# A change to a kernel

A Trainium2 kernel in Tile. Each change is traced through the code before it is run; then its result is given, and at the end why.

## The inputs

From the reference program:

~~~python
D_MODEL = 1024
BATCH = 1
SEQ = 1024
DEPTH = 2
GRID_W = 64
CTX_LEN = 256
N_MOD = 6
EPS = 1e-6
ROPE_THETA = 10000.0
BLOCK = 128
CONV_DIM = 512
MLA_HEADS = 8
MLA_Q_LORA = 256
MLA_KV_LORA = 128
MLA_NOPE = 64
MLA_ROPE = 32
MLA_V = 64
SWA_HEADS = 16
SWA_KV_HEADS = 4
SWA_HEAD_DIM = 64
WINDOW = 128
N_EXPERTS = 16
EC_CAPACITY = 2
D_FF_EXPERT = 1024
AB_SPLITS = [CONV_DIM, 2 * CONV_DIM, 3 * CONV_DIM, 3 * CONV_DIM + MLA_Q_LORA, 3 * CONV_DIM + MLA_Q_LORA + MLA_KV_LORA]
AB_IN = 3 * CONV_DIM + MLA_Q_LORA + MLA_KV_LORA + MLA_ROPE
AB_OUT = CONV_DIM + MLA_HEADS * MLA_V
SWA_QKV = (SWA_HEADS + 2 * SWA_KV_HEADS) * SWA_HEAD_DIM
N_EVEN = (DEPTH + 1) // 2
N_ODD = DEPTH // 2
kernel_name = "hybrid_dit_conv_mla_swa_ecmoe"
_drawn_inputs = setup_inputs
def setup_inputs(seed: int = 0) -> dict:
    key = jax.random.key(seed)
    ks = jax.random.split(key, 32)
    nrm = jax.random.normal
    D, F, E = D_MODEL, D_FF_EXPERT, N_EXPERTS
    f32 = jnp.float32
    return {
        "x": nrm(ks[0], (BATCH, SEQ, D), f32),
        "c": nrm(ks[1], (BATCH, D), f32),
        "ctx": nrm(ks[2], (BATCH, CTX_LEN, D), f32),
        "c_ctx": nrm(ks[3], (D,), f32),
        "mod_w": nrm(ks[4], (DEPTH, D, N_MOD * D), f32) * (0.5 * D ** -0.5),
        "mod_b": nrm(ks[5], (DEPTH, N_MOD * D), f32) * 0.01,
        "norm1_g": 1.0 + 0.01 * nrm(ks[6], (DEPTH, D), f32),
        "norm2_g": 1.0 + 0.01 * nrm(ks[7], (DEPTH, D), f32),
        "ab_w_in": nrm(ks[8], (N_EVEN, D, AB_IN), f32) * D ** -0.5,
        "conv_w": nrm(ks[9], (N_EVEN, 3, CONV_DIM), f32) * 3 ** -0.5,
        "conv_b": nrm(ks[10], (N_EVEN, CONV_DIM), f32) * 0.01,
        "mla_q_norm_g": 1.0 + 0.01 * nrm(ks[11], (N_EVEN, MLA_Q_LORA), f32),
        "mla_w_uq": nrm(ks[12], (N_EVEN, MLA_Q_LORA, MLA_HEADS * (MLA_NOPE + MLA_ROPE)), f32) * MLA_Q_LORA ** -0.5,
        "mla_kv_norm_g": 1.0 + 0.01 * nrm(ks[13], (N_EVEN, MLA_KV_LORA), f32),
        "mla_w_ukv": nrm(ks[14], (N_EVEN, MLA_KV_LORA, MLA_HEADS * (MLA_NOPE + MLA_V)), f32) * MLA_KV_LORA ** -0.5,
        "ab_w_out": nrm(ks[15], (N_EVEN, AB_OUT, D), f32) * AB_OUT ** -0.5,
        "swa_w_qkv": nrm(ks[16], (N_ODD, D, SWA_QKV), f32) * D ** -0.5,
        "swa_sink": nrm(ks[17], (N_ODD, SWA_HEADS), f32) * 0.5,
        "swa_w_out": nrm(ks[18], (N_ODD, SWA_HEADS * SWA_HEAD_DIM, D), f32) * (SWA_HEADS * SWA_HEAD_DIM) ** -0.5,
        "router_w": nrm(ks[19], (DEPTH, D, E), f32) * D ** -0.5,
        "exp_w_gate": nrm(ks[20], (DEPTH, E, D, F), f32) * D ** -0.5,
        "exp_w_up": nrm(ks[21], (DEPTH, E, D, F), f32) * D ** -0.5,
        "exp_w_down": nrm(ks[22], (DEPTH, E, F, D), f32) * F ** -0.5,
        "final_g": 1.0 + 0.01 * nrm(ks[23], (D,), f32),
    }
def setup_inputs(seed=0):
    import zlib
    import numpy as np
    out = dict(_drawn_inputs(seed))
    spreads = {}
    factors = {'ctx': 8.452,
     'mod_b': 4.027,
     'norm1_g': 22.716,
     'norm2_g': 64.0,
     'conv_b': 200.0,
     'mla_q_norm_g': 200.0,
     'mla_w_uq': 10.469,
     'mla_kv_norm_g': 200.0,
     'swa_sink': 8.0,
     'final_g': 200.0,
     'c_ctx': 3.152,
     'mla_w_ukv': 3.641,
     'swa_w_qkv': 2.741,
     'swa_w_out': 2.749}
    for name, (base, spread) in spreads.items():
        noise = np.random.default_rng([zlib.crc32(name.encode()), seed]).standard_normal(out[name].shape)
        drawn = base * np.exp(spread * noise) if base else spread * noise
        out[name] = __import__('jax').numpy.asarray(drawn.astype(out[name].dtype))
    for name, factor in factors.items():
        out[name] = (out[name] * factor).astype(out[name].dtype)
    return out
~~~

## The kernel

This version passes the check below. Parts that the changes do not touch are left out, as marked.

~~~python
import numpy as np
from functools import partial
from contextlib import ExitStack, contextmanager, nullcontext
import concourse.bass as bass
from concourse import mybir
from concourse._compat import with_exitstack
from concourse.masks import make_identity
F32 = mybir.dt.float32
QUEUES = {mybir.EngineType.PE, mybir.EngineType.Activation, mybir.EngineType.DVE, mybir.EngineType.Pool, mybir.EngineType.SP}
F32R = mybir.dt.float32r
BF16 = mybir.dt.bfloat16
I32 = mybir.dt.int32
# ... lines 13 to 18 left out
D = 1024
NX = 1024
NC = 256
NT = NX + NC
TC = NC // 128
TX = NX // 128
TT = NT // 128
# ... lines 26 to 30 left out
E = 16
# ... lines 32 to 80 left out
def hybrid_block_kernel(ctx, tc, A, out, dbg=None, upto=99):
# ... lines 82 to 136 left out
    def rstd_steps(pool_, ss, n, dim, tag, out=None):
# ... lines 138 to 145 left out
        for _ in range(3):
# ... lines 147 to 159 left out
    def rstd(*args):
        g = rstd_steps(*args)
        while True:
            try:
                next(g)
# ... lines 165 to 174 left out
    def scale_rows(pool_, l, s, i, g):
        t = mod_bcast(pool_, l, s, i, f"A{i}_{s}")
# ... lines 177 to 197 left out
    class Ahead:
# ... lines 199 to 206 left out
        def load(self):
            self.raw = [self.read(ring.tile([128, 2, D]), c) for c in range(3)]
            self.first = [ring.tile([128, 2, D], F32R) for _ in range(2)]
# ... lines 210 to 213 left out
        def last(self, W):
            self.raw.append(self.read(W.split.tile([128, 2, D], F32, tag="wl", bufs=4, name="raw3"), 3))
# ... lines 216 to 219 left out
    class Part:
# ... lines 221 to 244 left out
        def units(self):
# ... lines 246 to 254 left out
            return [(partial(load, k), partial(use, k)) for k in range(8)]
    class Row:
# ... lines 257 to 288 left out
        def units(self):
            return [(partial(self.load, k), partial(self.use, k)) for k in range(0, 8, 2)] + [(None, self.sum)]
    class Lent:
        def __init__(self, raw):
            self.tiles = {"modacc0": raw[:, 0], "modbr": raw[:, 1, :512]}
        def tile(self, shape, dtype, tag, **_):
            return self.tiles[tag]
    def modulations(parts, rows, ahead, late=0):
        a, b = [[u for x in xs for u in x.units()] for xs in (parts, rows)]
        for i in reversed([i for i, (load, _) in enumerate(b) if not load] if late else []):
            b.insert(i + late, b.pop(i))
        todo = sorted([((i + 0.5) / len(x), i, u) for x in (a, b) for i, u in enumerate(x)], key=lambda t: t[0])
        todo = [u for _, _, u in todo]
        loads = [load for load, _ in todo if load]
# ... lines 303 to 312 left out
    def steps(gen, n):
        for _ in range(n):
            next(gen, None)
    def transposes8(src, n=8):
        outs = []
        for b in range(0, n, 4):
# ... lines 319 to 321 left out
            outs.append(p)
        return outs
    def layer0_conv(hp, wp, cp):
        hT = [[hp.tile([128, 8, 256], F32R, name=f"hT{g}_{i}") for i in range(2)] for g in range(5)]
# ... lines 326 to 333 left out
        class Group:
# ... lines 335 to 369 left out
            def parts(self, b, other=pool):
                todo = []
                for i in range(2):
# ... lines 373 to 377 left out
                    todo.append((other if i else dve, hi, lo, p, sc, sh))
# ... lines 379 to 402 left out
        def aside():
            while between and next(between[0], 0) == 0:
# ... lines 405 to 448 left out
        between.append(groups[1].norm())
# ... lines 450 to 454 left out
        between.append(groups[2].norm())
# ... lines 456 to 459 left out
        for j in range(4):
# ... lines 461 to 468 left out
            def proj(f, g):
# ... lines 470 to 473 left out
                if j or g > 1:
                    calls[0] += 1
                    if calls[0] % 13 % 2 == 0:
                        next(rest, None)
# ... lines 478 to 486 left out
            for g in range(5):
# ... lines 488 to 490 left out
                def ahead(bs):
# ... lines 492 to 498 left out
                    if j == 0 and g < 2:
                        y = groups[g + 3]
                        y.sq(bs[0] // 2)
                        if bs[0]:
                            between.append(y.norm())
# ... lines 504 to 534 left out
    def latents(lp, hT, w, rest, kvT, kT, latT):
# ... lines 536 to 592 left out
        for g in range(5):
# ... lines 594 to 597 left out
            if g:
                steps(routers, 1)
# ... lines 600 to 605 left out
            if g == 0:
# ... lines 607 to 611 left out
                routers = load_routers("B", 0, (0, 1), scratch)
        return raws, lats[3:]
    def layer0_mixer():
# ... lines 615 to 632 left out
        with sbuf("l0a") as ap_, sbuf("l0t") as tp:
            V = [ap_.tile([128, 8, 2, 64], F32R, name=f"V{t}") for t in range(TT)]
            wk = [ap_.tile([128, 512], F32R, name=f"wk{i}") for i in range(2)]
            kT.append([ap_.tile([96, NT], F32R, name=f"kT1_{i}") for i in range(2)])
            qT = {}
            class Head:
                ops = {}
                def K(self, h, j, tag):
# ... lines 641 to 645 left out
                    if j in (0, 2, 4):
# ... lines 647 to 651 left out
                        ops.append((kh[:64, c0:c0 + n], kl[:64, c0:c0 + n], o))
                    if j in (1, 3, 4):
                        t0 = {1: 0, 3: 4, 4: 8}[j]
                        n = min(4, TT - t0)
# ... lines 656 to 659 left out
                        ops.append((qT[h][0][:, ts], qT[h][1][:, ts], p[:96, o0:o0 + n * 128]))
# ... lines 661 to 667 left out
            with sbuf("l0q") as qp:
# ... lines 669 to 687 left out
                def values(t):
# ... lines 689 to 692 left out
                    hilo(V[t][:, :, 0, :], V[t][:, :, 1, :], pv)
# ... lines 694 to 730 left out
                for t in range(2, TT):
# ... lines 732 to 734 left out
                    if t + 3 < TT:
# ... lines 736 to 740 left out
            if "q0" in dbg:
                for t in range(TT):
# ... lines 743 to 748 left out
            with sbuf("l0b") as bp, psum("l0s", S=(2, 2), M=(1, 1), T=(2, 1), O=(1, 1)):
                class Pair:
                    def __init__(self, h, g):
                        self.h, self.g = h, g
                        self.mxm = bp.tile([128, 2], F32, tag="mx", bufs=4, name="mx")
                        self.sm = [bp.tile([128, 3], F32, tag="sm", bufs=8, name="sm") for _ in range(2)]
# ... lines 755 to 790 left out
                    def T(self, u, c):
# ... lines 792 to 794 left out
                        n = min(4, TT - b0)
# ... lines 796 to 814 left out
                    def AV(self, i, nb=TT):
                        for b in range(2 * i, 2 * i + 2):
                            v = V[b][:, self.h].rearrange("p i d -> p (i d)")
# ... lines 818 to 862 left out
                steps_ = 8 + max(k for _, k in MLA_ORDER)
                few, pairs = {}, {}
                for step in range(steps_):
# ... lines 866 to 870 left out
                    for name, late in MLA_ORDER:
# ... lines 872 to 874 left out
                        stem, _, i = name.partition("@")
# ... lines 876 to 889 left out
    class Weights:
        def __init__(self, l, ring, split):
# ... lines 892 to 895 left out
            for e in range(E):
                for n in range(2):
                    for c in range(2):
                        for w in ("exp_w_gate", "exp_w_up"):
                            self.todo.append(A[w][l, e, c * 512:(c + 1) * 512, n * 512:(n + 1) * 512])
                for c in range(4):
                    cs = slice(c * 256, (c + 1) * 256)
                    w = A["exp_w_down"][l, e]
                    self.todo.append(w[cs, :] if e < E - 1 else w[:, cs])
        def load(self, n=1):
            for src in self.todo[:n]:
                raw = self.tile([128, src.shape[0] // 128, src.shape[1]])
                sp.dma_start(raw, src.rearrange("(k p) f -> p k f", p=128))
                self.raw.append(raw)
# ... lines 910 to 918 left out
        def convert(self, n, eng=None):
            for _ in range(n):
                self.ready.append(self.parts(self.raw.pop(0), eng))
# ... lines 922 to 927 left out
    class OutWeights:
# ... lines 929 to 936 left out
        def load(self, n):
            for c in range(len(self.raw), n):
                raw = self.pool.tile([128, 2, D], F32, tag="raw", bufs=self.bufs, name="raw")
                sp.dma_start(raw, self.w_dram[c * 256:(c + 1) * 256, :].rearrange("(k p) f -> p k f", p=128))
                self.raw.append(raw)
# ... lines 942 to 949 left out
    class Out:
        def __init__(self, l, w_out, res_x, res_c, h2x_, acc_x_, W, wp, yp):
# ... lines 952 to 961 left out
            if l == 0:
                self.pad()
        def pad(self):
            l, wp = self.l, self.wp
            for s in self.aff:
                r = self.router[s] = wp.tile([128, 8, 32], F32, tag=("rpair", "rP1")[s], name="rP")
                dve.memset(r[:, :, E:], 0.0)
                dve.tensor_copy(r[:, :, :E], router[l, s][0])
        def weights(self, c):
            h_, l_ = self.w_out.parts(c, self.W)
            self.wh.append(h_)
            self.wl.append(l_)
# ... lines 974 to 977 left out
        def scale_load(self, s):
            self.ng = self.wp.tile([128, D], F32, tag="h2", bufs=2, name="ng2")
            load_bcast(self.ng, A["norm2_g"], self.l * D, D)
            for i, n in ((4, "A2"), (3, "B2")):
                r = self.wp.tile([128, D], F32, tag=n, name=n)
                sp.dma_start(r, mod_row(self.l, s, i).partition_broadcast(128))
                self.mods[s].append(r)
# ... lines 985 to 987 left out
    class OutTile:
# ... lines 989 to 1005 left out
        def M(self, n, ks):
            o, ns = self.o, slice(n * 512, (n + 1) * 512)
            if 0 in ks:
# ... lines 1009 to 1012 left out
            for k in ks:
# ... lines 1014 to 1041 left out
                pool.tensor_tensor(self.h, self.h, self.o.mods[self.s][i], op=op)
        def store(self):
            sp.dma_start(self.o.h2(self.t), self.h)
        def T(self, b):
            self.pt[b] = bank("B", "pxT")
            for j in range(4):
                pe.transpose(self.pt[b][:, j * 128:(j + 1) * 128], self.x[:, (b * 4 + j) * 128:(b * 4 + j + 1) * 128], ident)
        def copy(self, b):
            if b == 0:
                self.xT = self.wp.tile([128, 8, 128], F32, tag="xT", bufs=1, name="xT")
            act.copy(self.xT[:, b * 4:b * 4 + 4, :], self.pt[b].rearrange("p (k t) -> p k t", t=128))
        def R(self):
            p = bank("B", "plT")
            for k in range(8):
                q = k % 4 * 32
                pe.matmul(p[q:q + 32, :128], self.o.router[self.s][:, k], self.xT[:, k], start=k < 4, stop=k >= 4)
            self.lT = self.wp.tile([128, 128], F32, tag="rb", bufs=2, name="lT")
            act.copy(self.lT, p[:, :128])
        def F(self):
            lg = self.o.lg
            if self.s not in lg:
                lg[self.s] = bank("C", "lg")
            self.lg = lg[self.s][:, self.i * E:(self.i + 1) * E]
            pe.matmul(self.lg, self.lT, fold, start=True, stop=True)
        def soft(self):
            a = self.o.aff[self.s][:, self.i, :]
            m, d = [(rp if self.s else self.wp).tile([128, 1], F32, tag=t, bufs=2, name=t) for t in ("rm", "rd")]
            dve.scalar_tensor_tensor(a, self.lg, self.o.rr[self.s][:, self.i:self.i + 1], router[self.o.l, self.s][1],
                                     op0=ALU.mult, op1=ALU.add)
            dve.tensor_reduce(m, a, axis=AX.X, op=ALU.max, negate=True)
            self.s_ = a, m, d
            if not self.s:
                self.soft_rest()
        def soft_rest(self):
            a, m, d = self.s_
            act.activation(a, a, AF.Exp, bias=m, accum_out=d)
            dve.reciprocal(d, d)
            dve.tensor_scalar(a, a, d, None, op0=ALU.mult)
    def mixer_out(l, w_out, res_x, res_c, h2x_, acc_x_, routed, W):
        with sbuf("ow", side="right" if l else None) as wp, psum("owp", A=(4, 1), B=(2, 1), C=(2, 1)), tc.manual_schedule(engines=QUEUES):
            ys = ExitStack()
            o = Out(l, w_out, res_x, res_c, h2x_, acc_x_, W, wp, [w_out.yp, ys.enter_context(sbuf("owy2"))] if l else [wp])
            tiles = [OutTile(o, t) for t in list(range(TC, TT)) + ([0, 1] if l == 0 else [])]
            o.first = tiles[0]
# ... lines 1086 to 1091 stand in the diff
            def take(g, n):
                for _ in range(n):
                    next(g, None)
            if l:
                tiles[0].yh, tiles[0].yl = w_out.y
                tiles[0].load_x()
                o.gate(0)
                tiles[1].load_y()
            else:
                tiles[0].load_y(w_out.yT)
                w_out.last(W)
                tiles[1].load_y()
# ... lines 1104 to 1110 stand in the diff
            if l == 0:
                tiles[0].hi()
                tiles[0].lo()
            for c in range(1, 4):
                o.weights(c)
            def steps(j):
                x, y, z = tiles[j], tiles[j - 1] if j else None, tiles[j + 1] if j + 1 < len(tiles) else None
                if j + 2 < len(tiles):
                    tiles[j + 2].load_y()
                if y:
                    y.xn(1)
                    y.keep()
                    y.sq(1)
                if z:
                    z.load_x()
                    if z.s not in o.mods:
                        o.gate(z.s)
                m0, m1 = x.M(0, range(8)), x.M(1, range(8))
                if j == 0:
                    z.hi()
                    z.lo()
# ... lines 1132 to 1141 stand in the diff
                    x.copy(0)
                    return
                for _ in range(9):
                    next(m0)
                    yield
                y.T(1)
# ... lines 1148 to 1153 stand in the diff
                y.R()
                yield
                if z:
                    z.hi()
                if not y.s:
                    if j == 1:
                        o.scale(0)
                    y.mul()
                for _ in range(4):
                    next(m0)
                    yield
                y.F()
                if not y.s:
                    y.soft()
                yield from m0
                x.xn(0)
                x.sq(0)
                for _ in range(9):
                    next(m1)
                    yield
                x.T(0)
                x.copy(0)
                if z:
                    z.lo()
                if not y.s:
                    y.add()
                    y.store()
                    if x.s:
                        o.scale_load(1)
                yield from m1
            def last(y):
                y.xn(1)
                y.keep()
                y.sq(1)
                y.T(1)
                if not y.s:
                    y.norm()
                y.copy(1)
                y.R()
                y.F()
                if not y.s:
                    y.soft()
                yield
                if not y.s:
# ... lines 1198 to 1204 left out
            if l == 0:
                rest = steps(8)
                take(rest, 20)
                def more():
# ... lines 1209 to 1212 left out
                    yield from last(tiles[9])
            else:
# ... lines 1215 to 1217 left out
                rest = last(tiles[7])
                next(rest)
                def more():
                    yield from rest
                    for _ in range(2):
# ... lines 1223 to 1226 left out
            for _ in route_x(wp, o.aff[0], l, tk, routed):
                next(fill, None)
# ... lines 1229 to 1232 left out
            if l == 0:
                W.convert(1)
                W.load(2)
                for y in tiles[8:]:
                    y.norm()
                o.scale(1)
                for y in tiles[8:]:
# ... lines 1240 to 1242 left out
                for y in tiles[8:]:
                    y.soft()
                def soft():
                    for y in tiles[8:]:
# ... lines 1247 to 1254 left out
    def load_routers(tag, l, ss, scratch):
# ... lines 1256 to 1270 left out
        for s, c, sh in cs:
# ... lines 1272 to 1275 left out
            router[l, s].append(rb)
# ... lines 1277 to 1308 left out
    def route_x(wp, aff, l, tk, routed):
# ... lines 1310 to 1313 left out
        work = [wp.tile([128, 128], F32, tag="rwork", bufs=2, name="work") for _ in range(2)]
# ... lines 1315 to 1412 left out
    class Last:
# ... lines 1414 to 1419 left out
        def put(self, c, p, gv, g2, y):
            cs = slice(c * 256, (c + 1) * 256)
            y = y[:, cs]
            dve.scalar_tensor_tensor(y, p, gv, g2[:, cs], op0=ALU.mult, op1=ALU.mult)
            hilo(self.yh[:, cs], self.yl[:, cs], y)
# ... lines 1425 to 1438 left out
    def moe(l, h2x_, acc_x_, routed, W, gates2, extra, last, early=None, then=None, finish=None, lent=[]):
        gi, gv, xgs = {}, {}, {}
        XG, XH, HH, YO = CFG[l]
        with sbuf("moe") as mp, psum("mop", A=(4, 1), B=(2, 1), C=(2, 1)):
# ... lines 1443 to 1451 left out
            def prep(e):
                xg = xgs.pop(e)
                xh = mp.tile([128, 8, 128], F32R, tag="xh", bufs=XH, name="xh")
                xl = mp.tile([128, 8, 128], F32R, tag="xl", bufs=XH, name="xl")
                for b, p in enumerate(transposes8(xg)):
                    bs = slice(b * 4, b * 4 + 4)
                    hilo(xh[:, bs, :], xl[:, bs, :], p.rearrange("p (k t) -> p k t", t=128))
                return xh, xl
# ... lines 1460 to 1464 left out
            def prep_ctx(cx):
                cT = mp.tile([128, 8, 128], F32, tag="cT", bufs=1, name="cT")
                for b, p in enumerate(transposes8(cx)):
                    act.copy(cT[:, b * 4:b * 4 + 4, :], p.rearrange("p (k t) -> p k t", t=128))
                return cT
# ... lines 1470 to 1475 left out
            with tc.manual_schedule(engines=QUEUES):
# ... lines 1477 to 1482 left out
                xT = prep(0)
# ... lines 1484 to 1486 left out
            def expert(e, xT, cT):
                look_up(e + (5 if l else 3))
                gather(e + 2)
                if e == 1:
                    next(early, None)
                xh, xl = xT
                es = slice((e % 4) * 32, (e % 4) * 32 + 32)
                hh, hl, late, pgu, sil, pcg = [], [], [], {}, {}, {}
                if l == 0:
                    chT = mp.tile([128, 8, 32], F32, tag="chT", bufs=2, name="chT")
                    if e % 4 == 3 and e + 1 < E or e == 0:
                        cx = gather_ctx(e + 1 if e else 0)
                def products(n, c):
# ... lines 1500 to 1507 left out
                        k = c * 4 + j
                        pe.matmul(pg, xh[:, k], gl[:, j], start=k == 0, stop=False)
                        pe.matmul(pg, xh[:, k], gh[:, j], start=False, stop=False)
                        pe.matmul(pu, xh[:, k], ul[:, j], start=k == 0, stop=False)
                        pe.matmul(pu, xh[:, k], uh[:, j], start=False, stop=False)
                        pe.matmul(pg, xl[:, k], gh[:, j], start=False, stop=k == 7)
                        pe.matmul(pu, xl[:, k], uh[:, j], start=False, stop=k == 7)
                    late.append((n, c, gr, ur))
                    if c:
                        sil[n] = mp.tile([128, 512], F32, tag="sil", bufs=2, name="sil")
                        act.activation(sil[n], pg, AF.Silu)
                        dve.tensor_tensor(sil[n], sil[n], pu, op=ALU.mult)
                def turn(n):
                    (p,) = transposes8(sil[n], 4)
                    hh.append(mp.tile([128, 4, 128], F32R, tag="hh", bufs=HH, name="hh"))
                    hl.append(mp.tile([128, 4, 128], F32R, tag="hl", bufs=HH, name="hl"))
                    hilo(hh[n], hl[n], p.rearrange("p (k t) -> p k t", t=128))
                def ctx_products():
                    for n, c, *raw in late:
                        for j in range(4):
                            k = c * 4 + j
                            for q in range(4):
                                pe.matmul(pcg[n][q * 32:q * 32 + 32, :], cT[:, k, es],
                                          raw[q // 2][:, j, (q % 2) * 256:(q % 2) * 256 + 256], start=k == 0, stop=k == 7)
                        if c:
                            csl[n] = mp.tile([64, 256], F32, tag="csl", bufs=2, name="csl")
                            cuc = mp.tile([64, 256], F32, tag="cuc", bufs=1, name="cuc")
                            act.copy(cuc, pcg[n][64:128, :])
                            act.activation(csl[n], pcg[n][:64, :], AF.Silu)
                            dve.tensor_tensor(csl[n], csl[n], cuc, op=ALU.mult)
                    late.clear()
                csl = {}
                def ctx_turn(n):
                    p = bank("B", "pct")
                    for j in range(2):
                        pe.transpose(p[:, j * 64:(j + 1) * 64], csl[n][:, j * 128:(j + 1) * 128], ident[:64, :64])
                    act.copy(chT[:, n * 4:n * 4 + 4, :].rearrange("p (c j) t -> p j c t", j=2),
                             p[:, :128].rearrange("p (j c t) -> p j c t", j=2, c=2))
                products(0, 0)
                products(0, 1)
                if l:
                    turn(0)
                elif e:
                    ctx_products()
# ... lines 1552 to 1559 stand in the diff
                elif e:
                    ctx_products()
                xT = prep(e + 1) if (l or not e) and e + 1 < E else None
                if l == 0 and not e:
                    cT = prep_ctx(cx)
                    ctx_products()
                    ctx_turn(0)
                cT_ = cT
# ... lines 1568 to 1576 stand in the diff
                    if k % 2 == 0:
# ... lines 1578 to 1587 stand in the diff
                    for n in range(2):
                        ns = slice(n * 512, (n + 1) * 512)
                        pe.matmul(pd[n], hh[k // 4][:, k % 4], w[2][:, k % 2, ns], start=k == 0, stop=False)
                        pe.matmul(pd[n], hh[k // 4][:, k % 4], w[1][:, k % 2, ns], start=False, stop=False)
                    for n in range(2):
                        ns = slice(n * 512, (n + 1) * 512)
                        pe.matmul(pd[n], hl[k // 4][:, k % 4], w[1][:, k % 2, ns], start=False, stop=k == 7)
                yo = mp.tile([128, D], F32, tag="yo", bufs=YO, name="yo")
                for n in range(2):
                    ns = slice(n * 512, (n + 1) * 512)
                    dve.scalar_tensor_tensor(yo[:, ns], pd[n], gv[e], g2[:, ns], op0=ALU.mult, op1=ALU.mult)
                pool.indirect_dma_start(out=acc_x_, out_offset=bass.IndirectOffsetOnAxis(ap=gi[e], axis=0),
                                        in_=yo, in_offset=None, compute_op=ALU.add)
                if e == 1:
                    next(early, None)
                if l == 0:
                    pc = bank("A", "pcd")[:, :256]
                    for k in range(8):
                        for q in range(4):
                            pe.matmul(pc[q * 32:q * 32 + 32, :], chT[:, k, :], wd[k // 2][0][:, k % 2, q * 256:(q + 1) * 256],
                                      start=k == 0, stop=k == 7)
                    out_ctx(e, pc)
                return xT, cT_
            cT = None
            early = early(mp.tile([128, 128], F32, name="ecol")) if early else iter(())
            with tc.manual_schedule(engines={mybir.EngineType.PE, mybir.EngineType.Pool}) if l == 0 else nullcontext():
# ... lines 1614 to 1620 stand in the diff
            W.less(mp)
            for p, _ in lent:
                W.less(p)
            pds, yo = {}, mp.tile([128, D], F32, tag="yo", bufs=YO, name="yo")
            def down(c, ks=range(8)):
                w = wd[c]
                if 0 in ks:
                    pds[c] = bank("C", "pd")[:, :256]
                for k in ks:
                    pe.matmul(pds[c], hh[k // 4][:, k % 4], w[2][:, k], start=k == 0, stop=False)
                    pe.matmul(pds[c], hh[k // 4][:, k % 4], w[1][:, k], start=False, stop=False)
                    pe.matmul(pds[c], hl[k // 4][:, k % 4], w[1][:, k], start=False, stop=k == 7)
            def put(c):
                last.put(c, pds[c], gv[e], g2, yo)
            if l == 1:
                with tc.manual_schedule(engines=QUEUES):
                    finish(last, down, put)
                return
            then()
            for ks in (range(4), range(4, 8)):
                for c in range(2):
# ... lines 1642 to 1655 stand in the diff
            def w_hi(n=1):
                for _ in range(n):
                    c = len(wh)
                    wh.append(wp.tile([128, 1536], F32R, tag="wh", bufs=8, name="wh1"))
                    act.copy(wh[c], w_qkv[c])
            def w_lo(eng):
                c = len(wl)
                wl.append(wp.tile([128, 1536], F32R, tag="wl", bufs=8, name="wl1"))
                eng.tensor_sub(wl[c], w_qkv[c], wh[c].bitcast(F32))
            class Tile:
                def __init__(self, t):
                    self.t, self.s, self.pp = t, 1 if t < TC else 0, {}
                    self.rows = slice((t - TC) * 128, (t - TC + 1) * 128)
                def load(self):
                    t = self.t
                    if t in x_first:
                        self.xt = x_first[t]
                    else:
                        self.xt = wp.tile([128, D], F32, tag="xt", bufs=3, name="xt")
                    if self.s:
                        pool.dma_start(self.xt, acc_c.rearrange("(t j) n -> t (j n)", j=4)[t * 128:(t + 1) * 128, :])
                    else:
                        if t not in x_first:
                            pool.dma_start(self.xt, acc_x[self.rows, :])
                def table(self):
                    if not self.s:
                        self.tb = wp.tile([128, 4, 64], F32, tag="rope", bufs=3, name="tb")
                        sp.dma_start(self.tb, A["rope64"][:, self.rows, :].rearrange("s p c -> p s c"))
                def P(self):
                    if not self.s:
                        self.pl = [last.spread(self.t - TC, n, "C") for n in range(2)]
                def add(self):
                    if not self.s:
                        for n in range(2):
                            ns = slice(n * 512, (n + 1) * 512)
                            dve.tensor_add(self.xt[:, ns], self.pl[n], self.xt[:, ns])
                        sp.dma_start(x1[self.rows, :], self.xt)
                    if "xo0" in dbg:
                        pool.dma_start(dbg["xo0"][self.t * 128:(self.t + 1) * 128, :], self.xt)
                def sq(self):
                    self.xr = wp.tile([128, D], F32, tag="xr", bufs=2, name="xr")
                    self.ss = wp.tile([128, 1], F32, tag="ss", bufs=3, name="ss")
                    act.activation(self.xr, self.xt, AF.Square, accum_out=self.ss)
                def norm(self):
                    r = rstd(wp, self.ss, 1, D, "r")
                    act.activation(self.xr, self.xt, AF.Copy, scale=r[:, 0:1])
                def T(self):
                    self.pt = transposes8(self.xr)
                    self.hh = wp.tile([128, 8, 128], F32R, tag="hh", bufs=2, name="hh")
                    self.hl = wp.tile([128, 8, 128], F32R, tag="hl", bufs=2, name="hl")
                def parts(self):
                    for b in range(2):
                        bs = slice(b * 4, b * 4 + 4)
                        h = wp.tile([128, 4, 128], F32, tag="h", bufs=2, name="h")
                        for k in range(4):
                            act.activation(h[:, k], self.pt[b][:, k * 128:(k + 1) * 128], AF.Identity,
                                           scale=cols[:, 2 + self.s, b * 4 + k:b * 4 + k + 1],
                                           bias=cols[:, self.s, b * 4 + k:b * 4 + k + 1])
                        act.copy(self.hh[:, bs], h)
                        dve.tensor_sub(self.hl[:, bs], h, self.hh[:, bs].bitcast(F32))
                def M(self, steps, *cols_):
                    if 0 in steps:
                        for c in cols_:
                            self.pp[c] = bank("A", "pqkv")
                    for k in steps:
                        for c in cols_:
                            cc = slice(c * 512, (c + 1) * 512)
                            mm3(self.pp[c], self.hh[:, k], self.hl[:, k], wh[k][:, cc], wl[k][:, cc], k == 0, k == 7)
                def rope(self, dst, src, nh, i):
                    tb = self.tb
                    t2 = wp.tile([128, 8, 64], F32, tag="rt2", bufs=1, name="rt2")[:, :nh]
                    r5 = src.rearrange("p h (a b q) -> p h a b q", a=2, b=2)
                    t5 = t2.rearrange("p h (a b q) -> p h a b q", a=2, b=2)
                    s4 = tb[:, i + 1, :].rearrange("p (a b q) -> p a b q", a=2, b=2)
                    dve.tensor_tensor(dst, src, tb[:, i, :].unsqueeze(1).to_broadcast([128, nh, 64]), op=ALU.mult)
                    for b in range(2):
                        dve.tensor_tensor(t5[:, :, :, b, :], r5[:, :, :, 1 - b, :],
                                          s4[:, :, b, :].unsqueeze(1).to_broadcast([128, nh, 2, 16]), op=ALU.mult)
                    dve.tensor_add(dst, dst, t2)
                def kv(self):
                    ks = wp.tile([128, 2, 4, 64], F32, tag="ks", bufs=2, name="ks")
                    act.copy(ks, self.pp[2].rearrange("p (i h d) -> p i h d", i=2, d=64))
                    rows = slice(self.t * 128, (self.t + 1) * 128)
                    if self.s:
                        sp.dma_start(kvd[rows], ks)
                        return
                    kr = wp.tile([128, 4, 64], F32, tag="kr", bufs=2, name="kr")
                    self.rope(kr, ks[:, 0], 4, 0)
                    sp.dma_start(kvd[rows, 0], kr)
                    sp.dma_start(kvd[rows, 1], ks[:, 1])
                def q(self, c):
                    if self.s:
                        return
                    if c == 0:
                        self.qs = wp.tile([128, 16, 64], F32, tag="qs", bufs=1, name="qs")
# ... lines 1751 to 1757 stand in the diff
                    z.load()
                x.table()
                w_hi(1)
                x.P()
                x.add()
                x.sq()
                y.P()
                w_hi(2)
                w_lo(dve)
                x.norm()
                w_lo(dve)
                while len(w_qkv) < 8:
                    load_qkv()
                x.T()
                x.parts()
                w_hi(1)
                w_lo(dve)
                w_lo(pool)
                y.add()
                y.sq()
                w_hi(2)
                w_lo(dve)
                w_lo(pool)
                y.norm()
                w_hi(2)
                w_lo(dve)
                w_lo(pool)
                lender = next(p for p, _ in ring.raws if p is not raw0)
                ring.less(lender)
                lent = [Lent(lender.tile([128, 2, D], F32, tag="raw", bufs=2, name="lent")) for _ in range(2)]
                rest = modulations([], [Row(l, r, ss, lent[i % 2], "B") for i, (l, r, ss) in enumerate(ROWS_NEXT)], 3, 2)
                for j in range(TT):
                    x = tiles[j]
                    x1_, x2 = tiles[j + 1:j + 2], tiles[j + 2:j + 3]
                    def turn():
                        for y in x1_:
                            y.T()
                            y.parts()
                    for y in x1_:
                        y.table()
                    for y in tiles[j + 4:j + 5]:
                        y.load()
                    if j == 0:
                        x.M(range(6), 2, 0, 1)
                        turn()
# ... lines 1803 to 1809 stand in the diff
                        tiles[j - 1].q(1)
                    for y in x2:
                        y.add()
                        y.sq()
                        y.norm()
                    if j:
                        steps(rest, 1)
                    x.kv()
                    if j > 1:
                        steps(rest, 1 if j < TT - 1 else 99)
# ... lines 1820 to 1826 stand in the diff
                            steps(rest, 1)
                            x.M(range(8), 1)
        if upto < 6:
            return
        st1.close()
        pre = OutWeights("pre1", A["swa_w_out"], 4)
        with sbuf("l1a") as ap_, sbuf("l1k", side="right") as kp, psum("l1s", S=(2, 2), B=(2, 1), O=(1, 1), R=(1, 1)):
            kT = [ap_.tile([128, 4, NT], F32R, name=f"k1T{i}") for i in range(2)]
            V = []
            for t in range(TT):
                ks = ap_.tile([128, 640], F32, tag="P", bufs=5, name="ks1")[:, :512].rearrange("p (i h d) -> p i h d", i=2, d=64)
                sp.dma_start(ks, kvd[t * 128:(t + 1) * 128])
                v = ap_.tile([128, 4, 2, 64], F32R, name=f"V1_{t}")
                pool.tensor_copy(v[:, :, 0, :], ks[:, 1])
                pool.tensor_sub(v[:, :, 1, :], ks[:, 1], v[:, :, 0, :].bitcast(F32))
                V.append(v)
                kk = ap_.tile([128, 5, 4, 128], F32R, tag=f"pt{t % 2}", bufs=2, name="kk")
                kk = kk.rearrange("p a b c -> p (a b c)")[:, :768].rearrange("p (a b c) -> p a b c", a=4, c=64)
                hilo(kk[:, :, 0, :], kk[:, :, 1, :], ks[:, 0])
                dve.tensor_copy(kk[:, :, 2, :], kk[:, :, 0, :].bitcast(F32))
                ts = slice(t * 128, (t + 1) * 128)
                for i in range(2):
                    p = bank("B", "pkt")
                    for j in range(4):
                        pe.transpose(p[:, j * 128:(j + 1) * 128].bitcast(F32R),
                                     kk[:, j, i:i + 2, :].rearrange("p i d -> p (i d)"), identr)
                    (act.copy if i else dve.tensor_copy)(kT[i][:, :, ts], p.rearrange("p (h t) -> p h t", t=128))
            mk = kp.tile([128, 2, 128], F32, name="mk")
            sp.dma_start(mk, A["band"].rearrange("m p s -> p m s"))
            mkb = ap_.tile([128, 2, 128], BF16, name="mkb")
            act.copy(mkb, mk)
            sinkb = ap_.tile([128, 16], F32, name="sinkb")
            load_bcast(sinkb, A["swa_sink"], 0, 16)
            nsink = ap_.tile([128, 16], F32, name="nsink")
            dve.tensor_scalar(nsink, sinkb, -1.0, None, op0=ALU.mult)
            qqs, yTs = {}, {}
            def q_block(i):
                qt = ap_.tile([128, 16, 64], F32, tag="qt", bufs=2, name="qt")
                sp.dma_start(qt.rearrange("p h d -> p (h d)"), qd[i * 128:(i + 1) * 128, :])
                qq = qqs[i] = ap_.tile([128, 16, 2, 64], F32R, tag="qq", bufs=2, name="qq")
                (pool.tensor_copy if i else act.copy)(qq[:, :, 0, :], qt)
                (pool if i else dve).tensor_sub(qq[:, :, 1, :], qt, qq[:, :, 0, :].bitcast(F32))
                yTs[i] = ap_.tile([128, 8, 128], F32, tag="yT", bufs=2, name="yT1")
            class Unit:
                def __init__(self, i, kv):
                    self.i, self.kv = i, kv
                    lo_b, hi_b = max(0, i - 1), min(TX - 1, i + 1)
                    self.nl = (hi_b - lo_b + 1) * 128
                    self.nk = NC + self.nl
                    self.l0 = NC + lo_b * 128
                    self.blocks = [0, 1] + [TC + b for b in range(lo_b, hi_b + 1)]
                    self.nb = len(self.blocks)
                    self.nm, self.sm, self.se_ = [ap_.tile([128, 4], F32, tag=t, bufs=4, name=t) for t in ("nm", "sm", "se")]
                    self.Sb, self.P, self.last, self.PT = {}, {}, {}, None
                def Q(self):
                    self.qp = bank("B", "pqT")
                    for j in range(4):
                        pe.transpose(self.qp[:, j * 128:(j + 1) * 128].bitcast(F32R),
                                     qqs[self.i][:, self.kv * 4 + j].rearrange("p i d -> p (i d)"), identr)
                def Qh(self):
                    self.qT = ap_.tile([128, 4, 128], F32R, tag="qT", bufs=2, name="qT1")
                    act.copy(self.qT, self.qp.rearrange("p (h t) -> p h t", t=128))
                def S(self, h):
# ... lines 1890 to 1916 left out
                def V(self, h):
# ... lines 1918 to 1945 left out
                def AV(self, j):
# ... lines 1947 to 1950 left out
                    v = V[self.blocks[j]][:, self.kv].rearrange("p i d -> p (i d)")
# ... lines 1952 to 1971 left out
            depth = max(k for _, k in SWA_ORDER)
# ... lines 1973 to 1999 left out
    with ExitStack() as st:
        split = st.enter_context(sbuf("split0", side="right"))
        W = Weights(0, ring, split)
# ... lines 2003 to 2012 left out
        def last():
            y = lp.tile([128, 2, D], F32R, tag="raw", bufs=1, name="ly")
            lasts.append(Last(lp.tile([128, 1], F32, name="idf"), lp.tile([128, NX], F32R, name="pick"), [y[:, 0], y[:, 1]]))
# ... lines 2016 to 2024 left out
        def load_qkv():
# ... lines 2026 to 2028 left out
            w_qkv.append(raw)
        x_first = {}
        def ahead():
# ... lines 2032 to 2034 left out
            for _ in range(4):
# ... lines 2036 to 2042 left out
    with ExitStack() as st:
        ring = st.enter_context(sbuf("ring1", side="right"))
        W = Weights(1, Ring([(ring, 4)] * 4 + [(pre.pool, 4)] * 4), ring)
# ... lines 2046 to 2054 left out
        with sbuf("fin") as fp:
# ... lines 2056 to 2058 left out
            def finish(last, down, put):
                xs = []
                ss = fp.tile([128, TX, 2], F32, name="ss")
                for j in range(TX // 2):
                    xs.append(W.tile([128, 2, D]))
# ... lines 2064 to 2075 left out
                def norm(t, n):
                    s, v, y, w = [fp.tile([128, 4], F32, tag="s", bufs=12, name="s")[:, :n] for _ in range(4)]
# ... lines 2078 to 2092 left out
                down(0, range(4))
                down(1, range(4))
                down(0, range(4, 8))
                put(0)
                down(1, range(4, 8))
                put(1)
                down(2)
                put(2)
                half(0)
                half(1)
                down(3)
                put(3)
# ... lines 2105 to 2186 left out
~~~

## The check

Each version is built for the chip and then run in the instruction-level simulator with its race detector on. The run must end, and the outputs must be finite and agree with the reference within bounds. A version can fail by a data race, a semaphore race, a deadlock, NaN or inf, wrong values, a read of memory that it has not written, or a refusal by the build. The simulator fills memory that was never written with NaN and refuses most reads of bytes that still belong to an earlier tile. Tile gives a tile its slot at its first write; tiles of one tag take their slots in the order in which the code first writes them, while other ready work may be reordered; a deadlock over slots is found when the kernel is built. The race detector takes semaphore waits and drains, with what follows from them, as order. Queue order serves between TensorE's matmuls and transposes, except in the row-tile case below; on another engine it does not order a compute instruction's write after an earlier compute instruction's read, whatever the distance. It also counts as data races, when nothing orders them, two engines on one PSUM bank and 32-partition quadrant, reads included; two matmuls from different row tiles of one tiling mode into one bank and quadrant; and two Pool instructions in which different Q7 cores both read or both write the same 16 partitions, the cores being counted from each operand's start partition. A wait on an engine's compute instruction covers its earlier compute instructions. Most reads of SBUF or PSUM bytes last written under another tensor's name are refused, padding included.

## Change 1, to the kernel above

~~~diff
--- before.py
+++ after.py
@@ -1086,6 +1086,7 @@
             routers = iter(())
             if l:
                 routers = load_routers("B", l, (0,), wp.tile([128, 8, 128], F32, tag="xn", bufs=2, name="scratch"))
+                next(routers)
             def run(g):
                 for _ in g:
                     pass
@@ -1104,7 +1105,6 @@
                 tiles[0].load_x()
                 o.gate(0)
             o.scale_load(0)
-            next(routers, None)
             tk = wp.tile([128, 418], F32, name="tk")
             sp.dma_start(tk, A["route"])
             o.weights(0)
@@ -1132,10 +1132,8 @@
                     for ks in ([0], [1], [2, 3], [4, 5], [6, 7]):
                         yield from x.M(0, ks)
                         yield from x.M(1, ks)
-                        if l and ks[0] >= 2:
+                        if ks[0] == 6:
                             next(routers, None)
-                    if l:
-                        o.pad()
                     x.xn(0)
                     x.sq(0)
                     x.T(0)
@@ -1148,6 +1146,9 @@
                 if not y.s:
                     y.norm()
                 y.copy(1)
+                if l and j == 1:
+                    next(routers, None)
+                    o.pad()
                 for _ in range(5):
                     next(m0)
                     yield
@@ -1552,8 +1553,6 @@
                 products(1, 0)
                 if l == 0:
                     turn(0)
-                    if e:
-                        ctx_turn(0)
                 products(1, 1)
                 if l:
                     turn(1)
@@ -1568,9 +1567,9 @@
                 if e == E - 1:
                     if l == 0:
                         turn(1)
-                        ctx_turn(1)
+                        ctx_turn(0)
                         table(AF.Exp, sil[1][:, 0:1])
-                    return hh, hl, chT if l == 0 else None, None
+                    return hh, hl, chT if l == 0 else None, partial(ctx_turn, 1)
                 pd = [bank("C", "pd") for _ in range(2)]
                 wd = []
                 for k in range(8):
@@ -1578,10 +1577,12 @@
                         wd.append(W.get())
                     if l == 0 and k == 0:
                         turn(1)
-                    if l == 0 and k == 4:
+                        if e:
+                            ctx_turn(0)
+                    if l == 0 and k == 2:
                         ctx_turn(1)
-                        if e:
-                            xT = prep(e + 1)
+                    if l == 0 and k == 4 and e:
+                        xT = prep(e + 1)
                     if l == 0 and k == 6 and e % 4 == 3:
                         cT_ = prep_ctx(cx)
                     w = wd[k // 2]
@@ -1614,7 +1615,7 @@
                 for e in range(E - 1):
                     xT, cT = expert(e, xT, cT)
                 e = E - 1
-                hh, hl, chT, _ = expert(e, xT, cT)
+                hh, hl, chT, ctx_rest = expert(e, xT, cT)
             wd = [W.get(pool if c % 2 else None) for c in range(4)]
             last = last()
             last.choose(gi[e], mp.tile([128, NX], F32, tag="xg", bufs=XG, name="tokens"))
@@ -1642,14 +1643,15 @@
                     down(c, ks)
             for c in range(2):
                 put(c)
+            ctx_rest()
+            for c in range(2, 4):
+                down(c)
+                put(c)
             pc = bank("A", "pcd")[:, :256]
             for k in range(8):
                 for q in range(4):
                     pe.matmul(pc[q * 32:q * 32 + 32, :], chT[:, k, :], wd[q][0][:, k], start=k == 0, stop=k == 7)
             out_ctx(e, pc)
-            for c in range(2, 4):
-                down(c)
-                put(c)
     def layer1_mixer(st1, last, load_qkv, w_qkv, cols, x_first):
         with sbuf("l1w") as wp, psum("l1p", A=(4, 1), B=(2, 1), C=(2, 1)):
             wh, wl = [], []
@@ -1751,7 +1753,7 @@
                     self.rope(self.qs[:, c * 8:(c + 1) * 8, :], self.pp[c].rearrange("p (h d) -> p h d", d=64), 8, 2)
                     if c == 1:
                         sp.dma_start(qd[self.rows, :], self.qs.rearrange("p h d -> p (h d)"))
-            tiles = [Tile(t) for t in (2, 3, 4, 5, 6, 7, 8, 0, 9, 1)]
+            tiles = [Tile(t) for t in (2, 3, 4, 5, 6, 7, 0, 8, 1, 9)]
             with tc.manual_schedule(engines=QUEUES):
                 x, y = tiles[:2]
                 for z in tiles[:4]:
@@ -1803,7 +1805,7 @@
                         x.M(range(6, 8), 2, 0, 1)
                     for y in x2:
                         y.P()
-                    if j not in (0, 1, 8):
+                    if j not in (0, 1, 7):
                         turn()
                     if j:
                         x.M(range(8), 2)
@@ -1820,7 +1822,7 @@
                     if not x.s:
                         if j:
                             x.M(range(8), 0)
-                        if j in (1, 8):
+                        if j in (1, 7):
                             turn()
                         x.q(0)
                         if j:
~~~

### Trace

1. The hunks in order.
   - `mixer_out` 1086: `next(routers)` is called as soon as the layer 1 generator is made. Its scratch has tag "xn", bufs=2.
   - 1104: the later `next(routers, None)` goes.
   - 1132: in `steps(0)` one call, at `ks[0] == 6`, replaces three. `o.pad()` leaves this place.
   - 1148: in `steps(1)` of layer 1, after `y.copy(1)`, come one call and `o.pad()` (tag "rpair").
   - 1552, 1568, 1578: `ctx_turn(0)` and `ctx_turn(1)` move (bank "B", `csl`, `chT`). `prep(e + 1)` stays at k == 4. The last expert returns `partial(ctx_turn, 1)`.
   - 1614: that value is bound to `ctx_rest`.
   - 1642: `ctx_rest()` and `down`/`put` for c = 2, 3 come before the context down product (banks "B", "C", "A").
   - 1751: the tile order becomes 2, 3, 4, 5, 6, 7, 0, 8, 1, 9.
   - 1803, 1820: the late `turn()` is at j = 7 instead of 8.

2. Routers. Does `o.pad()` run before its reader? Its reader is `pe.matmul(p[q:q + 32, :128], self.o.router[self.s][:, k], ...)` in `y.R()`. The first `R` for layer 1 is in `steps(1)`, after `y.copy(1)` and the new `o.pad()`, so `self.router[0]` exists by then. `soft` reads `router[self.o.l, self.s][1]` later still. Calls on the generator before this reader were one plus three; now they are one, one and one. Whether three resumptions finish `router[l, s]` depends on the left-out body of `load_routers`, so this place remains undecided.

3. Does the scratch slot close a cycle? Tag "xn" has two slots, and the scratch takes one by its early write. Assuming `xn` uses this tag, tile 0 takes the other in `steps(0)`. Tile 1's `x.xn(0)` comes after `yield from m0` in `steps(1)`, later than the last router call there. A reuse of the scratch slot therefore waits on instructions issued before it, and no cycle follows from the printed lines.

4. `ctx_turn` in layer 0, first trip e = 0. `products(1, 1)` is followed by `ctx_products()` and `ctx_turn(0)` in the `not e` branch. At k = 0 `turn(1)` runs and `if e` is false. At k = 2 `ctx_turn(1)` runs. `csl[0]` and `csl[1]` were both written by `ctx_products`, which walks `late` for n = 0 and 1.

5. Middle trip e = 7. The first `ctx_products()` handles n = 0 and writes `csl[0]`. The second handles n = 1. `ctx_turn(0)` then runs at k = 0 and `ctx_turn(1)` at k = 2. Tag "csl" has two slots; expert 8's `csl[0]` is first written after expert 7's turns, which were issued earlier. `chT` has two slots and its reader `pc` follows the k loop. Both halves, `chT[:, 0:4]` and `chT[:, 4:8]`, are written by then. At k = 4 `prep(8)` still uses the old `cT`; `prep_ctx` is at k = 6, after all reads of `cT` by expert 7. This closes.

6. Last trip e = 15 of layer 0. `turn(1)` and `ctx_turn(0)` run before the return, and `ctx_rest()` runs `ctx_turn(1)` on `csl[1]`. The product reading `chT[:, k]` for k = 4..7 is issued after `ctx_rest()`. Its transposes need `ident[:64, :64]` and bank "B", evacuated by `act.copy`, a legal PSUM reader. For layer 1 the partial is returned and the function returns after `finish`, never calling it. The `table(AF.Exp, ...)` call keeps its place.

7. The tail. `down(0)` and `down(1)` hold the two banks of "C"; `put(0)` and `put(1)` read them before `down(2)` takes one. `pds[3]` follows likewise. `pc` is in "A", a separate tag, and `wd[q][0]` stays held until its matmul is issued. `last.put` writes columns 512:1024 of `y`, as it did earlier, only sooner. No new overlap appears.

8. Tile order and `turn()`. By index the tiles are 0:2, 1:3, 2:4, 3:5, 4:6, 5:7, 6:0, 7:8, 8:1, 9:9. `turn()` transposes the next tile and must run exactly once per j. At j = 0 it is inside `if j == 0`. At j = 1 and 7 it is after `x.M(range(8), 0)`, under `if not x.s`; tiles 3 and 8 have s = 0, so it runs. At j = 6 and 8 the tiles are 0 and 1, and the early call runs. At j = 9 `x1_` is empty. Every tile gets its `T` and `parts`.

9. Query stores. Who writes `qd`? The only printed writer is in `q`: `if c == 1: sp.dma_start(qd[self.rows, :], ...)`. `q(0)` fills heads 0..7 of `self.qs` and stores nothing. `q(1)` is called only by `tiles[j - 1].q(1)` under `if j`.
   - j = 1: calls `q(1)` of tile 2, storing rows 0:128.
   - j = 6: calls it for tile 7, storing rows 640:768.
   - j = 7: tile 0, which returns through `if self.s`.
   - j = 8: tile 8, rows 768:896.
   - j = 9: tile 1, which returns.
   
   Tile 9 sits at index 9, so its `q(1)` would need j = 10, while `range(TT)` ends at 9.

10. Is there a call after the loop? At j = 9 the tile has s = 0: `x.M(range(8), 0)`, `x.q(0)`, `steps(rest, 1)` and `x.M(range(8), 1)` run, and the next line is `if upto < 6:`. Nothing is left out between them. `pp[1]` of tile 9 is computed but never read. In the earlier order the last tile was 1, a context tile, and tile 9 at index 8 was served by j = 9. The reorder removes that service.

11. The reader: `q_block(i)` does `sp.dma_start(qt..., qd[i * 128:(i + 1) * 128, :])`. For i = 7 that is rows 896:1024, exactly tile 9's `self.rows` = (9 − 2)·128 onward. No printed line writes these rows. `Q` then transposes them and the scores of the last query block depend on them. By the simulator's rule such bytes are NaN, so the fault is a read of never-written memory, with NaN as its consequence.

12. K and V of tile 9 are safe: `x.kv()` runs at j = 9 and stores `kvd` rows 1152:1280.

13. Weighing. The context turns, the tail and the turn schedule close. The router count stays open behind left-out lines. The missing `q(1)` of tile 9 is certain on every schedule. The likely first failure is the load of `qd[896:1024]` in layer 1 attention, as an unwritten read; NaN in the output is the alternative label.

Verdict before the run: it reads memory that it has not written, or goes out of bounds (chance of passing: 3 in 100).

### Result

The version produced NaN or inf.

~~~text
NonfiniteError: qd_80 has 131072 nan elements, 100%
~~~

## Trying a fix

Steps 9 to 11 found this fault. The 131072 NaN elements of `qd_80` are the 128 rows by 1024 columns of `qd[896:1024]`, 100% of that read. A repair must supply tile 9's `q(1)` after its `x.M(range(8), 1)`; one call behind the loop keeps the new order.

~~~diff
--- before.py
+++ after.py
@@ -1829,4 +1829,5 @@
                             steps(rest, 1)
                             x.M(range(8), 1)
+                tiles[-1].q(1)
         if upto < 6:
             return
~~~

The call reads `pp[1]` of tile 9, fills heads 8 to 15 of the `qs` tile that `q(0)` began, and stores rows 896:1024. It takes no slot beyond the `rt2` one that every rope reuses, and its table is still the newest of three. The remaining risk is a hidden fault in layer 1's router calls or in the reordered context products; the build has already accepted both, so a pass is likely. Chance of passing: 90 in 100.

The patched version passed the check.

The run confirms the cause: with tile 9's `q(1)` in place the check passes. It does not prove the router calls or the moved context turns one by one, and the patched version was not run on a chip. The patch cures the fault and keeps the new order. A `q(1)` at the end of the last trip would serve too.

## Why change 1 failed

The rule is the check's: memory that was never written is NaN. The loop finishes each tile's queries one trip late, so the last tile never gets its `q(1)`. Before the change that was context tile 1, for which `q` returns at `if self.s`. That the load in `q_block(7)` is the site is likely.

A chip would be harmed (not run): the last query block would use whatever DRAM held. This follows from the code.

The trace in hindsight. Steps 9 to 11 decided it, and they hold. The fault came as NaN in `qd` itself, not as the refused read that step 13 put first; the alternative it named was NaN in the output.

Step 5 is false in "`prep(8)` still uses the old `cT`": `prep` takes `xgs.pop(e)` and writes `xh` and `xl`; among the printed lines it is `ctx_products` that reads `cT`.

Step 2 left the three router calls open, on left-out lines. Step 3 rested on an assumed tag. The patched version keeps those calls, the moved context turns, the new tail and the new tile order, so the check accepts them together.

To carry over. When a tile order changes in a loop that finishes tile j − 1 during trip j, check which tile comes last: its deferred step is never run, so it must be one whose step does nothing, or the step must be called once more, at the end of the last trip or after the loop.
